# A change to a kernel

A Trainium2 kernel in Tile. Each change is traced through the code before it is run; then its result is given, and at the end why.

## The inputs

From the reference program:

~~~python
D_MODEL = 1024
BATCH = 1
SEQ = 256
DEPTH = 2
HEAD_DIM_ATTN = 64
N_HEADS_SB = 8
N_HEADS_DIL = 8
WIDTH_SB = N_HEADS_SB * HEAD_DIM_ATTN
WIDTH_DIL = N_HEADS_DIL * HEAD_DIM_ATTN
ATTN_WIDTH = WIDTH_SB + WIDTH_DIL
DIL_CONFIGS = ((128, 1), (512, 4), (2048, 16))
Q_BLOCK = 128
NUM_BUCKETS = 32
MAX_DISTANCE = 2048
N_HEADS_MLSTM = 8
HEAD_DIM_MLSTM = D_MODEL // N_HEADS_MLSTM
MLSTM_WIDTH = N_HEADS_MLSTM * HEAD_DIM_MLSTM
MLSTM_CHUNK = 128
CONV_WIDTH = 4
FORGET_BIAS_LO = 3.0
FORGET_BIAS_HI = 6.0
D_FF = 2816
N_EVEN = (DEPTH + 1) // 2
N_ODD = DEPTH // 2
EPS = 1e-6
N_EVEN_2 = (DEPTH + 1) // 2
N_ODD_2 = DEPTH // 2
HEAD_DIM = 64
NEG = -1e30
BIG = 1e30
NORM_EPS = 1e-6
N_BUCKETS = 32
MAX_DISTANCE_2 = 1024
N_BIAS_HEADS = 8
NSA_HEADS = 8
NSA_KV_HEADS = 2
NSA_GROUP = NSA_HEADS // NSA_KV_HEADS
CMP_LEN = 32
CMP_STRIDE = 16
CMP_HIDDEN = 256
SLC_BLOCK = 64
SLC_TOPN = 16
NSA_WINDOW = 512
NSA_QBLOCK = 128
MOBA_HEADS = 8
MOBA_BLOCK = 256
MOBA_TOPK = 3
MLA_HEADS = 4
def setup_inputs(seed=0):
    out = dict(first_inputs(seed))
    for name, value in second_inputs(seed + 1).items():
        if name != "x":
            out[name + "_2"] = value
    return out
def setup_inputs(seed=0):
    import zlib
    import numpy as np
    out = dict(_drawn_inputs(seed))
    spreads = {}
    factors = {'mlstm_head_g': 3.473,
     'rel_table_2': 3.129,
     'final_norm_2': 8.362,
     'norm_mix_2': 8.0,
     'norm_ffn_2': 3.498,
     'nsa_pos_k_2': 8.0,
     'nsa_pos_v_2': 8.0,
     'nsa_ck_w1_2': 4.53,
     'nsa_ck_w2_2': 5.074,
     'mla_q_norm_2': 8.0,
     'mla_kv_norm_2': 8.0,
     'mla_w_q_up_2': 3.111,
     'swa_sinks_2': 46.57}
    for name, (base, spread) in spreads.items():
        noise = np.random.default_rng([zlib.crc32(name.encode()), seed]).standard_normal(out[name].shape)
        drawn = base * np.exp(spread * noise) if base else spread * noise
        out[name] = jnp.asarray(drawn.astype(out[name].dtype))
    for name, factor in factors.items():
        out[name] = (out[name] * factor).astype(out[name].dtype)
    return out
~~~

## The kernel

This version passes the check below. Parts that the changes do not touch are left out, as marked.

~~~python
import math
from contextlib import ExitStack
import numpy as np
import concourse.bass as bass
import concourse.tile as tile
from concourse import mybir
import concourse._compat as _compat
def _warn_once_fixed(msg, *args, **kwargs):
    kwargs.pop("level", None)
_compat.warn_once_per_call_stack = _warn_once_fixed
# ... lines 11 to 16 stand in the diff
PSUM = bass.MemoryType.PSUM
T = 256
D = 1024
K = 8
FF = 2816
EPS = 1e-6
NEG = -1e30
def _bucket(dist, max_distance):
    d = np.maximum(dist, 1).astype(np.float32)
    lg = np.log((d / np.float32(16)).astype(np.float32)).astype(np.float32)
    lg = (lg / np.float32(math.log(max_distance / 16)) * np.float32(16)).astype(np.float32)
    return np.where(dist < 16, np.maximum(dist, 0), np.minimum(16 + lg.astype(np.int32), 31))
def _constants():
    c = {}
    i = np.arange(128)
    r, q = i[:, None], i[None, :]
    f = np.float32
# ... lines 34 to 40 stand in the diff
    c["c_sq"] = sq
    u = np.arange(384)
    delta = 255 - u
    oh = np.zeros((32, 2, 384), f)
    add = np.zeros((8, 2, 384), f)
    for j, md in enumerate((2048, 1024)):
        b = _bucket(np.maximum(delta, 0), md)
        oh[b, j, u] = 1.0
        oh[:, j, delta < 0] = 0.0
    cnt = ((delta <= 128).astype(int) + (delta % 4 == 0) + (delta % 16 == 0))
    with np.errstate(divide="ignore"):
        add[:, 0] = np.where((delta < 0) | (cnt == 0), NEG, np.log(np.maximum(cnt, 1)))
    add[:, 1] = np.where(delta < 0, NEG, 0.0)
    c["c_oh"] = oh
    c["c_add"] = add
    z = np.zeros((128, 256), f)
    z[np.arange(256)[None, :] > 128 + i[:, None]] = NEG
    c["c_causal"] = z
    rep = np.zeros((128, 128 + 8), f)
# ... lines 60 to 64 left out
    lc = np.zeros((128, 2, 2, 32), f)
    for j, win in enumerate((512, 128)):
        b = _bucket(np.arange(win), 1024)
        for o, q in enumerate((1, 0)):
            for p in range(128):
                n = np.bincount(b[q * 128 + p + 1:], minlength=32)
                with np.errstate(divide="ignore"):
                    lc[p, j, o] = np.where(n > 0, np.log(np.maximum(n, 1)), NEG)
    c["c_lc"] = lc
    inv = (10000.0 ** (-(np.arange(0, 64, 2, dtype=np.float32)) / np.float32(64))).astype(f)
    ang = (np.arange(T, dtype=f)[:, None] * inv[None, :]).astype(f).T
    rope = np.zeros((64, 2, T), f)
# ... lines 77 to 85 stand in the diff
    def __init__(self, ctx, tc, A):
        self.tc, self.nc, self.A, self.ctx = tc, tc.nc, A, ctx
        self.NR, self.NS = 5, 3
        self.const = ctx.enter_context(tc.tile_pool(name="const", bufs=1))
        self.raw = ctx.enter_context(tc.tile_pool(name="raw", bufs=self.NR))
        self.spl = ctx.enter_context(tc.tile_pool(name="spl", bufs=self.NS))
        self.wk = ctx.enter_context(tc.tile_pool(name="wk", bufs=1))
        self.psum = ctx.enter_context(tc.tile_pool(name="psum", bufs=1, space=PSUM))
# ... lines 94 to 98 left out
        self.srt = None
# ... lines 100 to 104 left out
    def pump(self, defer=False):
        nc = self.nc
        if self.late:
            nc.vector.tensor_tensor(*self.late, OP.subtract)
            self.late = None
        while True:
            moved = False
            if self.n_load < len(self.queue) and self.n_load - self.n_split < self.NR:
                src, a, b = self.queue[self.n_load]
                t = self.raw.tile([128, a, b], FT, name="raw", tag="raw")
                nc.sync.dma_start(t, src)
                self.raws[self.n_load] = t
                self.n_load += 1
                moved = True
            if self.n_split < self.n_load and self.n_split - self.n_used < self.NS:
                src, a, b = self.queue[self.n_split]
                t = self.raws.pop(self.n_split)
                hi = self.spl.tile([128, a, b], FR, name="whi", tag="whi")
                lo = self.spl.tile([128, a, b], FR, name="wlo", tag="wlo")
                self.spls[self.n_split] = (hi, lo)
                self.n_split += 1
                moved = True
                if defer:
                    nc.scalar.activation(hi, t, AF.Copy)
                    self.late = lo, t, hi.bitcast(FT)
                    return
                self.split(hi, lo, t)
            if not moved:
                return
    def get(self, i=0, pump=True):
        if pump or self.late and self.n_split - 1 <= self.n_used + i:
            self.pump()
        return self.spls[self.n_used + i]
    def used(self, pump=True, defer=False):
        self.spls.pop(self.n_used)
        self.n_used += 1
        if pump:
            self.pump(defer)
    def split(self, hi, lo, x):
        self.nc.scalar.activation(hi, x, AF.Copy)
        self.nc.vector.tensor_tensor(lo, x, hi.bitcast(FT), OP.subtract)
    def mm3(self, out, w, wi, x, xi, start, stop):
        mm = self.nc.tensor.matmul
        (wh, wl), (xh, xl) = w, x
        mm(out, wh[wi], xh[xi], start=start, stop=False, skip_group_check=True)
        mm(out, wh[wi], xl[xi], start=False, stop=False, skip_group_check=True)
        mm(out, wl[wi], xh[xi], start=False, stop=stop, skip_group_check=True)
    def mm3s(self, todo, k):
        mm = self.nc.tensor.matmul
        for low in range(2):
            for out, (wh, wl), wi, (xh, xl), first in todo:
                if low:
                    mm(out, wh[:, k, wi], xl[:, k, :], start=False, stop=(k == K - 1), skip_group_check=True)
                else:
                    mm(out, wh[:, k, wi], xh[:, k, :], start=(first and k == 0), stop=False, skip_group_check=True)
                    mm(out, wl[:, k, wi], xh[:, k, :], start=False, stop=False, skip_group_check=True)
    def mm(self, out, w, x, start=True, stop=True):
        self.nc.tensor.matmul(out, w, x, start=start, stop=stop, skip_group_check=True)
    def bank(self, name="pw"):
        return self.psum.tile([128, 512], FT, name=name, tag="w", bufs=4)
    def abank(self, i, name="pa"):
        return self.psum.tile([128, 512], FT, name=name, tag=f"a{i}", bufs=1)
    def acc(self):
        return [self.abank(i, "pacc") for i in range(4)]
    def small(self, name, shape, src):
        t = self.const.tile(shape, FT, name=name)
        self.nc.gpsimd.dma_start(t, src)
        return t
    def bcast_rows(self, src, dims):
        return bass.AP(tensor=src.tensor, offset=src.offset, ap=[[0, 128]] + dims)
    def setup(self):
        nc, A, c = self.nc, self.A, self.const
# ... lines 177 to 181 left out
        ones = c.tile([128, 128], FT, name="ones")
        nc.gpsimd.memset(ones, 1.0)
        self.ones = ones
# ... lines 185 to 188 left out
        ident = c.tile([128, 128], FT, name="ident")
        nc.gpsimd.affine_select(out=ident, in_=ones, pattern=[[1, 128]], compare_op=OP.is_equal, fill=0.0, base=0,
                                channel_multiplier=-1)
        self.ident = ident
        self.x = self.wk.tile([128, K, T], FT, name="x", tag="x")
        nc.scalar.preload_act_table_set("silu_and_others")
        self.free_b = False
        return xin
    def setup_gains(self):
        nc, c = self.nc, self.const
        p = self.bank("pgain")
        nc.tensor.transpose(p[:, 0:96], self.grow, self.ident[0:96, 0:96])
# ... lines 201 to 204 left out
    def setup_late(self):
        nc, A, c = self.nc, self.A, self.const
        rows = {}
        for i, names in enumerate((("ada_b_2", "norm_mix_2", "norm_ffn_2"),
# ... lines 209 to 212 left out
            for name in names:
                v = A[name]
                m = int(np.prod(v.shape)) // 128
                nc.gpsimd.dma_start(t[n:n + m, :], bass.AP(tensor=v.tensor, offset=v.offset, ap=[[128, m], [1, 128]]))
                rows[name] = (i, n, m)
                n += m
            rows[i] = (t, n)
        csq = c.tile([128, 4, 128], FT, name="csq")
        nc.gpsimd.dma_start(csq, A["c_sq"][:, 0:4, :])
# ... lines 222 to 228 stand in the diff
        self.cw2 = c.tile([128, 2, 2, 64], FT, name="cw2")
        for i, n2 in enumerate(("nsa_ck_w2_2", "nsa_cv_w2_2")):
            nc.gpsimd.dma_start(self.cw2[:, i], A[n2][0].rearrange("(k p) d -> p k d", p=128))
# ... lines 232 to 238 stand in the diff
        for i in range(2):
            t, n = rows[i]
            p = self.bank("pprow")
            nc.tensor.transpose(p[:, 0:n], t[0:n, :], self.ident[0:n, 0:n])
# ... lines 243 to 246 left out
        self.cr = c.tile([128, 3, 128], FR, name="csr")
        nc.gpsimd.tensor_copy(self.cr[:, 0, :], self.ident)
# ... lines 249 to 253 left out
        self.gfin = cols("final_norm_2")
        self.cw = cols("mlstm_conv_w").rearrange("p (j m) -> p j m", j=4)
        self.hg = cols("mlstm_head_g")
        self.gq, self.gkv = cols("mla_q_norm_2"), cols("mla_kv_norm_2")
# ... lines 258 to 265 stand in the diff
        gain = self.nxt[0] == "gain"
        if gain:
            self.xh = self.wk.tile([128, K, T], FR, name="xnh")
            self.xl = self.wk.tile([128, K, T], FR, name="xnl")
            self.xn = (self.xh, self.xl)
        def copy(q):
            p = self.abank(q)
            for b in range(2):
                for k in range(2):
                    kk = 2 * q + k
                    nc.tensor.transpose(p[:, k * 256 + b * 128: k * 256 + b * 128 + 128],
                                        xin[:, b, kk * 128:(kk + 1) * 128], self.ident)
# ... lines 278 to 280 left out
            if gain:
                for k in range(2):
                    g = self.g[:, self.nxt[1], 2 * q + k:2 * q + k + 1]
                    nc.scalar.activation(self.xh[:, 2 * q + k, :], p[:, k * 256:(k + 1) * 256], AF.Copy, scale=g)
# ... lines 285 to 295 left out
        self.pump(True)
        for q in (2, 3):
            copy(q)
        self.pump(True)
        self.warm(9)
        for q in (2, 3):
            self.pre_low(q)
        self.pump()
        for q in range(4):
            self.square(self.x[:, 2 * q:2 * q + 2, :], q == 0, q == 3, nc.vector)
    def prepare(self):
        nc, A = self.nc, self.A
        self.strips = {}
        for j, table in ((0, A["rel_bias"]), (1, A["rel_table_2"])):
# ... lines 310 to 329 left out
            for q in range(4):
                p = self.bank("pstrip")
                self.mm(p, self.flip, f[:, 2 * q:2 * q + 2, :])
                nc.scalar.activation(s[:, 2 * q:2 * q + 2, :], p.rearrange("p (h j) -> p h j", h=2), AF.Copy)
            for i in ((0,), (1, 2))[j]:
                if i == 2:
                    nc.gpsimd.affine_select(out=s, in_=s, pattern=[[0, 8], [1, 256]], compare_op=OP.is_gt, fill=NEG,
# ... lines 337 to 341 left out
        nc, A, ap = self.nc, self.A, self.ph
# ... lines 343 to 380 left out
    def rsqrt(self, u, shape):
# ... lines 382 to 385 left out
        stt, tt = nc.vector.scalar_tensor_tensor, nc.vector.tensor_tensor
# ... lines 387 to 390 left out
        stt(t, t, 25.244674682617188, a, op0=OP.add, op1=OP.mult)
        stt(t, t, -42.85636520385742, a, op0=OP.add, op1=OP.mult)
        stt(y, t, 49.0879020690918, y, op0=OP.add, op1=OP.mult)
        return y
    def square(self, src, first, last, eng=None):
        tt = (eng or self.nc.gpsimd).tensor_tensor
# ... lines 397 to 400 left out
        sq = self.wk.tile([128, 512], FT, name="sq", bufs=2)
# ... lines 402 to 406 left out
    def r_cols(self, ps, n=D, s=None):
        v = self.wk.tile([128, 2], FT, name="st_v", bufs=2)
        self.col_sums(ps, self.sums if s is None else s, col=self.ones[:, 0:1])
# ... lines 410 to 414 left out
    def col_sums(self, ps, s, first=True, last=True, col=None):
# ... lines 416 to 419 left out
    def eps_cols(self, ps, v=None):
# ... lines 421 to 425 left out
    def r_rows(self, ps, y, name="rB"):
# ... lines 427 to 429 left out
    def pre_pair(self, q):
# ... lines 431 to 453 left out
        sq = wk.tile([128, 512], FT, name="sq", bufs=2)
# ... lines 455 to 467 left out
    def pre_sums(self, q):
# ... lines 469 to 471 left out
        sq = self.sqs.pop(q)
# ... lines 473 to 485 left out
    def pre_end(self):
# ... lines 487 to 493 left out
        self.rc = self.rsqrt(self.psr[:, 0:2], [128, 2])
# ... lines 495 to 497 left out
        _, l, j, _ = self.nxt
        shift = self.mod[:, l, 24 * j:24 * j + 8]
        xg = self.xg
        for q in range(4):
# ... lines 502 to 508 left out
            for k in (2 * q, 2 * q + 1):
                nc.vector.scalar_tensor_tensor(self.xl[:, k, :], xg[:, k, :], shift[:, k:k + 1],
                                               self.xh[:, k, :].bitcast(FT), op0=OP.add, op1=OP.subtract)
        self.xn = (self.xh, self.xl)
    def moe_prep(self, l):
        nc = self.nc
        self.srow = self.wk.tile([128, D], FT, name="srow", tag="t8a")
        self.srt = self.wk.tile([128, 16], FT, name="srt")
        shift = [self.mod[:, l, 24 + k:25 + k].to_broadcast([128, 128]) for k in range(K)]
        for q in range(2):
            p = self.bank("psrow")
            for k in range(4):
                self.mm(p[:, k * 128:(k + 1) * 128], shift[4 * q + k], self.ident, start=(k == 0))
            nc.scalar.activation(self.srow[:, q * 512:(q + 1) * 512], p, AF.Copy)
# ... lines 523 to 525 left out
        nc.vector.tensor_copy(self.srt, p[:, 0:16])
        nc.scalar.preload_act_table_set("sigmoid_and_others")
# ... lines 528 to 533 left out
    def post_scale(self):
        k, tile = self.post.pop(0)
        self.nc.scalar.activation(self.og[:, k, :], tile, AF.Copy, scale=self.post_g[:, k:k + 1])
    def post_add(self, i, k, tile, scale=True):
        nc, wk = self.nc, self.wk
        if i % 2 == 0:
            self.sqp = wk.tile([128, 512], FT, name="sq", bufs=2) if i else self.ss
# ... lines 541 to 544 left out
        if scale and i < 7 and len(self.post) > 1:
            self.post_scale()
        self.sums = [t[:, o:o + T] for t in (self.ss, self.sqp) for o in (0, T)]
    def post_norm(self, ev=None):
# ... lines 549 to 551 left out
        self.pump(True)
        ps = self.bank("prs")
        self.eps_cols(ps, ev)
        self.col_sums(ps, self.sums, False)
        self.warm(6)
        r = self.p_rows(self.bank("prs"), self.rsqrt(ps[:, 0:2], [128, 2]))
        self.free_b = False
        tt = nc.vector.tensor_tensor
        def mult(q):
            s = slice(2 * q, 2 * q + 2)
            tt(og[:, s, :], og[:, s, :], r[:, None, :].to_broadcast([128, 2, T]), OP.mult)
        for k in range(2):
            tt(og[:, k, :], og[:, k, :], r, OP.mult)
            tt(self.x[:, k, :], og[:, k, :], self.x[:, k, :], OP.add)
        for q in range(4):
# ... lines 567 to 572 left out
            if q < 3:
                s = slice(2 * q + 2, 2 * q + 4)
                tt(self.x[:, s, :], og[:, s, :], self.x[:, s, :], OP.add)
            if q:
                self.pre_sums(q - 1)
# ... lines 578 to 587 stand in the diff
        self.free_b = True
        for k in (2 * q, 2 * q + 1):
            nc.vector.scalar_tensor_tensor(self.x[:, k, :], tiles[k], gate[:, k:k + 1], self.x[:, k, :],
                                           op0=OP.mult, op1=OP.add)
        self.pre_pair(q)
# ... lines 593 to 609 left out
    def ffn(self, l, j):
        with self.tc.tile_pool(name="ff", bufs=1) as fp:
# ... lines 612 to 614 left out
    def _ffn(self, l, j, fp):
# ... lines 616 to 619 left out
        h, ps = {}, {}
        st = {}
        def gate_up(f, which):
            w = self.get()
            p = self.bank(("pg", "pu")[which])
            for m in range(2):
                for k in range(K):
                    self.mm3(p[:, m * 256:(m + 1) * 256], w, (slice(None), k, slice(m * 128, (m + 1) * 128)),
                             xn, (slice(None), k, slice(None)), start=(m == 0 and k == 0), stop=(k == K - 1))
# ... lines 629 to 631 left out
            ps[f, which] = p
# ... lines 633 to 635 left out
        def evac(f):
            g, u = ps.pop((f, 0)), ps.pop((f, 1))
            sg = fp.tile([128, 512], FT, name="sg", bufs=2)
            nc.vector.tensor_tensor(sg.rearrange("p (m t) -> p m t", m=2), g.rearrange("p (m t) -> p m t", m=2),
                                    st["r"][:, None, :].to_broadcast([128, 2, T]), OP.mult)
            nc.scalar.activation(sg, sg, AF.Silu)
            nc.vector.tensor_tensor(sg, sg, u, OP.mult)
            hi = fp.tile([128, 512], FR, name="hh", bufs=2)
            lo = fp.tile([128, 512], FR, name="hl", bufs=2)
            self.split(hi, lo, sg)
            h[f] = (hi, lo)
        def down(f):
            w = self.get()
            hh = h.pop(f)
# ... lines 650 to 655 left out
            for i, (kk, m) in enumerate(order):
                self.mm3(acc[m // 2][:, (m % 2) * 256:(m % 2) * 256 + 256],
                         w, (slice(None), kk, slice(m * 128, (m + 1) * 128)),
# ... lines 659 to 719 left out
        for _ in range(2):
# ... lines 721 to 765 left out
    def fill_out(self, acc, x, r, c, pump=True, order=range(4)):
# ... lines 767 to 777 left out
    def run(self, *gens):
        for g in gens:
            for _ in g:
                pass
# ... lines 782 to 804 left out
    def pv(self, o, h, v, w, first=True):
# ... lines 806 to 853 left out
    def attn0(self):
        nc, wk, tc = self.nc, self.wk, self.tc
        with tc.tile_pool(name="at0", bufs=1) as ap:
# ... lines 857 to 861 left out
            def done(g, j):
                def f(p):
# ... lines 864 to 868 left out
                    else:
                        V[g] = ap.tile([128, 2, 256], FT, name="v", bufs=3)
                        for b in range(2):
                            nc.scalar.activation(V[g][:, b, :], p[:, b * 256:(b + 1) * 256], AF.Copy,
                                                 scale=st["c"][:, b:b + 1])
# ... lines 874 to 877 left out
            first = self.proj_first(xn)
# ... lines 879 to 902 left out
            def sel(h):
# ... lines 904 to 997 left out
    def mlstm(self):
        nc, wk, tc, A = self.nc, self.wk, self.tc, self.A
        with tc.tile_pool(name="ml0", bufs=1) as ap:
# ... lines 1001 to 1003 left out
            turn = iter([1, 0, 2, 3])
            more = self.alt(0, 1)
            def bank():
                i = next(turn, None)
                return more() if i is None else self.abank(i, "pf")
# ... lines 1009 to 1014 left out
            first = self.proj_first(xn)
            rc = self.r_cols(self.abank(2))
# ... lines 1017 to 1134 left out
            scale = 1.0 / math.sqrt(128)
            def s0(h):
                q, k = Q[h // 2][:, 0, h % 2, :], Q[h // 2][:, 1, h % 2, :]
                e = self.bank("pe")
                sel = self.ident[0:8, h:h + 1].to_broadcast([8, 128])
# ... lines 1140 to 1166 left out
            def s2(h):
# ... lines 1168 to 1183 left out
                if a:
                    hs = ap.tile([128, 2, T], FT, name="ml_h", bufs=2)
                    sq = ap.tile([128, 512], FT, name="ml_sq")
# ... lines 1187 to 1191 left out
            def s3(h):
# ... lines 1193 to 1195 left out
                hs, sq = st[j, "h"]
# ... lines 1197 to 1207 left out
            def s4(h):
# ... lines 1209 to 1212 left out
                hs, _ = st.pop((j, "h"))
# ... lines 1214 to 1265 left out
    def ada_finish(self):
        nc = self.nc
        if self.ada_n < 48:
            self.ada_end = 48
            with self.tc.tile_pool(name="adaf", bufs=1) as ap:
# ... lines 1271 to 1292 left out
    def ev(self):
        nc, wk, tc, A = self.nc, self.wk, self.tc, self.A
        with tc.tile_pool(name="ev", bufs=1) as ap:
# ... lines 1296 to 1307 left out
            def done_q(c):
                def f(p):
                    nc.scalar.activation(qk[:, 2 * c:2 * c + 2, :], p.rearrange("p (a t) -> p a t", a=2), AF.Copy,
                                         scale=0.125)
# ... lines 1312 to 1321 left out
            def done_b(g, j):
                def f(p):
                    if j == 0:
                        Q[g] = ap.tile([128, 4, T], FT, name="qkb", bufs=2)
                    if j < 2:
                        nc.scalar.activation(Q[g][:, 2 * j:2 * j + 2, :], p.rearrange("p (a t) -> p a t", a=2), AF.Copy,
                                             scale=(0.125, 1.0)[j])
# ... lines 1329 to 1379 left out
            live = ap.tile([128, 1], FT, name="live")
# ... lines 1381 to 1505 left out
    def low_norm(self, src, nt, g, n, ap, name):
        nc, wk = self.nc, self.wk
        sq = ap.tile([128, nt, T], FT, name=name + "sq")
# ... lines 1509 to 1512 left out
        rc = self.r_cols(self.bank("prs"), n, s=[sq[:, 0, :]])
# ... lines 1514 to 1522 left out
    def od(self):
        nc, wk, tc, A = self.nc, self.wk, self.tc, self.A
        with tc.tile_pool(name="od", bufs=1) as ap:
# ... lines 1526 to 1552 left out
            def done_q(c):
                def f(p):
                    nc.scalar.activation(qk[:, 8 + 2 * c:10 + 2 * c, :], p.rearrange("p (a t) -> p a t", a=2), AF.Copy,
                                         scale=0.125)
# ... lines 1557 to 1569 left out
            def up_q():
                w = self.get()
                qn = self.low["qn"]
                for hp in range(2):
# ... lines 1574 to 1579 left out
                    nc.scalar.activation(qk[:, 2 * hp:2 * hp + 2, :], p.rearrange("p (a t) -> p a t", a=2), AF.Copy,
                                         scale=s192)
# ... lines 1582 to 1593 left out
            def up_kv():
# ... lines 1595 to 1599 left out
                for hp in range(2):
                    p = bank()
                    for a in range(2):
                        h = 2 * hp + a
                        self.mm3(p[:, a * 256:(a + 1) * 256], w, (slice(None), 0, slice(h * 256, h * 256 + 128)),
                                 kvn, (slice(None), 0, slice(None)), start=(a == 0), stop=True)
                    nc.scalar.activation(qk[:, 4 + 2 * hp:6 + 2 * hp, :], p.rearrange("p (a t) -> p a t", a=2), AF.Copy)
                    yield
                for b in range(2):
                    p = bank()
                    wv = [x[:, 0, :].rearrange("p (h c) -> p h c", c=256)[:, :, 128:256] for x in w]
                    self.mm3(p, kvn, (slice(None), 0, slice(b * 128, (b + 1) * 128)), wv,
                             (slice(None), slice(None), slice(None)), start=True, stop=True)
# ... lines 1613 to 1616 left out
            mix = [wk.tile([128, 2, 4, T], FR, name="mixA", tag="t8a")]
# ... lines 1618 to 1639 left out
            def s2(i):
# ... lines 1641 to 1649 left out
                else:
                    h = i - 8
                    if h == 0:
                        mix.append(wk.tile([128, 2, 4, T], FR, name="mixB", tag="xnh"))
# ... lines 1654 to 1658 left out
            self.run(fill)
            self.out_rest(acc, mix, mod=1)
    def plan_moe(self, l):
        A = self.A
# ... lines 1663 to 1670 left out
                self.plan(w[:, 0:2], 2, 1024)
                self.plan(w[:, 2:4], 2, 1024)
    def route(self, ap, also, onehot):
        nc, A = self.nc, self.A
        AX = mybir.AxisListType.X
# ... lines 1676 to 1741 stand in the diff
            if self.srt is None:
                self.moe_prep(l)
# ... lines 1744 to 1767 stand in the diff
            bank = [self.bank() for _ in range(4)]
            def place(e, banks=(1, 1, 2, 3)):
                P = PP[e]
                x = ap.tile([128, K, 512], FR, name="xe", bufs=2)
                for a in range(2):
                    X[e + a] = [x[:, :, i * 256 + a * 128:i * 256 + (a + 1) * 128] for i in range(2)]
                for k in range(K):
                    p = bank[banks[k % 4]]
                    for o, src in ((0, hh), (256, hl)):
                        for b in range(2):
                            self.mm(p[:, o:o + 256], src[:, b, k * 128:(k + 1) * 128],
# ... lines 1779 to 1788 stand in the diff
                PT[e] = ap.tile([128, T], FR, name="PT", bufs=4)
                nc.vector.tensor_scalar(PT[e], p[:, 0:256], io[:, 128:129], None, op0=OP.is_equal)
                WS[e] = ap.tile([128, 1], FT, name="wslot", bufs=4)
                nc.vector.tensor_copy(WS[e], p[:, 256:257])
            def gate_up(e, i):
                for c in range(2):
                    w = self.get(0, False)
                    for k in range(4):
                        self.mm3(bank[i], X[e], (slice(None), 4 * c + k, slice(None)), w, (slice(None), k, slice(None)),
# ... lines 1798 to 1803 stand in the diff
                            self.pump()
# ... lines 1805 to 1812 stand in the diff
                lo = ap.tile([128, 512], FR, name="hel", bufs=2)
                self.split(hi, lo, p)
                H[e] = (hi, lo)
            def down(e):
# ... lines 1817 to 1828 stand in the diff
                    self.used(True, True)
                y = wk.tile([128, 2, D], FR, name="y", tag=("t8a", "t8b")[e % 2])
                yh, yl = y[:, 0], y[:, 1]
                for n in range(2):
                    s = slice(n * 512, (n + 1) * 512)
                    nc.scalar.activation(yh[:, s], ps[n], AF.Copy, scale=WS[e])
                    nc.vector.scalar_tensor_tensor(yl[:, s], ps[n], WS[e], yh[:, s].bitcast(FT), op0=OP.mult,
                                                   op1=OP.subtract)
                Y[e] = (yh, yl)
            def back(e):
                for k in range(K):
                    o = acc[k // 2][:, (k % 2) * 256:(k % 2) * 256 + 256]
                    for i in range(2):
# ... lines 1842 to 1865 stand in the diff
    def overflow(self, l, ap, hh, hl, W, rk, rkT, mxi, acc):
        nc, wk, tc, io, A = self.nc, self.wk, self.tc, self.iota, self.A
        most = nc.values_load(mxi[0:1, 0:1], min_val=0, max_val=T)
        with tc.If(most > 128):
            for e in range(16):
                P = ap.tile([128, 2, 128], FT, name="P2", tag="P", bufs=3)
                nc.vector.scalar_tensor_tensor(P, io[:, None, 0:128].to_broadcast([128, 2, 128]), 128.0,
                                               rk[:, :, e:e + 1].to_broadcast([128, 2, 128]),
                                               op0=OP.add, op1=OP.is_equal)
# ... lines 1875 to 1877 left out
                for k in range(K):
                    p = self.bank("p2")
                    for i, src in enumerate((hh, hl)):
                        for b in range(2):
                            self.mm(p[:, 0:128], src[:, b, k * 128:(k + 1) * 128].bitcast(FT), P[:, b, :],
# ... lines 1883 to 1893 left out
                s = ap.tile([128, 512], FT, name="s2", tag="sge", bufs=2)
# ... lines 1895 to 1897 left out
                for f in range(4):
                    nc.tensor.transpose(p[:, f * 128:(f + 1) * 128], s[:, f * 128:(f + 1) * 128], self.ident)
# ... lines 1900 to 1902 left out
                self.mm(p[:, 0:256], self.ident_r[0:16, e:e + 1].to_broadcast([16, 128]), rkT)
                for b in range(2):
                    self.mm(p[:, 256:257], P[:, b, :], W[:, b, e:e + 1], start=False, stop=(b == 1))
                pt = ap.tile([128, T], FT, name="pt2", tag="hel", bufs=2)
                nc.vector.tensor_scalar(pt, p[:, 0:256], -128.0, io[:, 128:129], op0=OP.add, op1=OP.is_equal)
                ws = ap.tile([128, 1], FT, name="ws2", tag="wslot", bufs=4)
                nc.vector.tensor_copy(ws, p[:, 256:257])
                ps = [self.bank("p2"), self.bank("p2")]
                w = s2[:, 2048:4096].rearrange("p (k c) -> p k c", k=2)
                for c in range(2):
                    nc.sync.dma_start(w, A["moe_w_down_2"][l, e].rearrange("(k p) c -> p k c", p=128)[:, 2 * c:2 * c + 2])
                    for f in range(2):
                        ff = 2 * c + f
                        for n in range(2):
                            self.mm(ps[n], hT[:, ff * 128:(ff + 1) * 128], w[:, f, n * 512:(n + 1) * 512],
                                    start=(ff == 0), stop=(ff == 3))
                y = wk.tile([128, D], FT, name="y2", tag="t8a")
                for n in range(2):
                    nc.scalar.activation(y[:, n * 512:(n + 1) * 512], ps[n], AF.Copy, scale=ws)
# ... lines 1922 to 1926 left out
    def final(self):
        self.store(self.xg, self.rc)
    def store(self, x, r=None):
        nc = self.nc
        i = 0
        for b in range(2):
            for q in range(2):
                p = self.bank("pout")
                for k in range(4):
                    nc.tensor.transpose(p[:, k * 128:(k + 1) * 128], x[:, 4 * q + k, b * 128:(b + 1) * 128], self.ident)
# ... lines 1937 to 1945 left out
def body(tc, A, out, stages=STAGES):
# ... lines 1947 to 1954 left out
    with ExitStack() as ctx:
        P = Prog(ctx, tc, A)
        P.out = out
# ... lines 1958 to 1966 left out
        P.nxt = need[stages[0]]
# ... lines 1968 to 1972 left out
        else:
            with tc.tile_pool(name="ff", bufs=1) as P.fp:
# ... lines 1975 to 1996 left out
_OUTS = [((1, T, D), "float32")]
def kernel(**inputs):
# ... lines 1999 to 2001 left out
    arrays, A = {}, {}
# ... lines 2003 to 2005 left out
        A[name] = nc.dram_tensor(f"in_{name}_dram", a.shape, mybir.dt.from_np(a.dtype), kind="ExternalInput").ap()
    for name, a in _constants().items():
        arrays[name] = a
        A[name] = nc.dram_tensor(name, a.shape, mybir.dt.from_np(a.dtype), kind="ExternalInput").ap()
    shape, dtype = _OUTS[0]
# ... lines 2011 to 2015 left out
~~~

## The check

Each version is built for the chip and then run in the instruction-level simulator with its race detector on. The run must end, and the outputs must be finite and agree with the reference within bounds. A version can fail by a data race, a semaphore race, a deadlock, NaN or inf, wrong values, a read of memory that it has not written, or a refusal by the build. The simulator fills memory that was never written with NaN and refuses most reads of bytes that still belong to an earlier tile. Tile gives a tile its slot at its first write; tiles of one tag take their slots in the order in which the code first writes them, while other ready work may be reordered; a deadlock over slots is found when the kernel is built. The race detector takes semaphore waits and drains, with what follows from them, as order. Queue order serves between TensorE's matmuls and transposes, except in the row-tile case below; on another engine it does not order a compute instruction's write after an earlier compute instruction's read, whatever the distance. It also counts as data races, when nothing orders them, two engines on one PSUM bank and 32-partition quadrant, reads included; two matmuls from different row tiles of one tiling mode into one bank and quadrant; and two Pool instructions in which different Q7 cores both read or both write the same 16 partitions, the cores being counted from each operand's start partition. A wait on an engine's compute instruction covers its earlier compute instructions. Most reads of SBUF or PSUM bytes last written under another tensor's name are refused, padding included.

## Change 1, to the kernel above

~~~diff
--- before.py
+++ after.py
@@ -11,6 +11,7 @@
 _compat.log.warn_once_per_call_stack = _warn_once_fixed
 FT = mybir.dt.float32
 FR = mybir.dt.float32r
+BF = mybir.dt.bfloat16
 I32 = mybir.dt.int32
 AF = mybir.ActivationFunctionType
 OP = mybir.AluOpType
@@ -34,7 +35,7 @@
     sq = np.zeros((128, 6, 128), f)
     sq[:, 0] = np.where(r >= q, -1.0, 0.0)
     sq[:, 1] = -1.0
-    sq[:, 2] = np.where(r < q, 1.0, 0.0)
+    sq[:, 2] = np.where(r < q, 1.0, 0.0) + 1024.0 * (r == q)
     sq[:, 3] = r + q == 127
     sq[:, 4] = np.where(r < q, 0.0, NEG)
     sq[:, 5] = np.where(r <= q, 0.0, NEG)
@@ -77,9 +78,11 @@
     rope[:, 0] = np.concatenate([np.cos(ang), np.cos(ang)])
     rope[:, 1] = np.concatenate([-np.sin(ang), np.sin(ang)])
     c["c_rope"] = rope
-    it = np.zeros((128, 129), f)
+    it = np.zeros((128, 273), f)
     it[:, :128] = np.arange(128)
     it[:, 128] = np.arange(128)
+    it[:, 145:] = 1024 + np.arange(128)
+    it[:, 129:145] = -np.finfo(f).tiny * np.tri(4, k=-1).reshape(1, 16)
     c["c_iota"] = it
     return c
 class Prog:
@@ -222,7 +225,8 @@
         neg = self.wk.tile([128, 2, 128], FT, name="neg", tag="t8a")
         nc.gpsimd.dma_start(neg, A["c_sq"][:, 4:6, :])
         self.csq = csq
-        self.negtri, self.negone, self.tri, self.flip = (csq[:, i, :] for i in range(4))
+        self.negtri, self.negone, _, self.flip = (csq[:, i, :] for i in range(4))
+        self.count = c.tile([128, 2, 128], BF, name="count")
         self.wif = self.small("wif", [128, K, 16], A["mlstm_w_in"][0][:, 4096:4112].rearrange("(k p) c -> p k c", p=128))
         self.bg = self.small("bg", [8, 2], A["mlstm_b_gates"][0].rearrange("(j h) -> h j", j=2))
         self.wng = self.small("wng", [128, K, 24], A["ev_w_in_2"][0][:, 1280:1304].rearrange("(k p) c -> p k c", p=128))
@@ -232,7 +236,7 @@
         self.rep = self.small("rep", [128, 136], A["c_rep"])
         self.rw = self.small("rw", [128, K, 16], A["router_w_2"].rearrange("(k p) e -> p k e", p=128))
         self.rb = self.small("rb", [128, 16], self.bcast_rows(A["router_b_2"], [[1, 16]]))
-        self.iota = self.small("iota", [128, 129], A["c_iota"])
+        self.iota = self.small("iota", [128, 273], A["c_iota"])
         self.dram = self.ctx.enter_context(self.tc.tile_pool(name="dram", bufs=1, space=bass.MemoryType.DRAM))
         yield
         pcol = c.tile([128, 2, 128], FT, name="pcol")
@@ -258,8 +262,8 @@
         self.pos = pcol[:, 1, rows["nsa_pos_k_2"][1]:rows["nsa_pos_k_2"][1] + 32].rearrange("p (i j) -> p i j", i=2)
         self.ada_c = cols("c_2")
         nc.scalar.activation(self.ada_c, self.ada_c, AF.Silu)
-        self.dn = c.tile([128, 4], FT, name="dn")
-        nc.gpsimd.tensor_scalar(self.dn, self.iota[:, 0:4], -1.0, 4.0, op0=OP.mult, op1=OP.add)
+        nc.gpsimd.tensor_copy(self.count[:, 0, :], csq[:, 2, :])
+        nc.gpsimd.tensor_copy(self.count[:, 1, :], self.ones)
         yield
     def load_x(self, xin):
         nc = self.nc
@@ -578,10 +582,10 @@
         self.pre_sums(3)
         self.pre_end()
         self.pump()
-    def warm(self, n):
+    def warm(self, n, after=None):
         p = self.bank("pwarm")
-        for _ in range(n):
-            self.mm(p[:, 0:128], self.ident, self.ident)
+        for i in range(n):
+            self.mm(p[:, 0:128], self.ident, self.ident if i or after is None else after)
     def mod_pair(self, tiles, l, j, q):
         nc = self.nc
         gate = self.mod[:, l, 24 * j + 16:24 * j + 24]
@@ -1676,66 +1680,63 @@
         def new(name, shape):
             return ap.tile(shape, FT, name="rt_" + name)
         rb, p = self.rb, self.prt
+        tt, stt = nc.vector.tensor_tensor, nc.vector.scalar_tensor_tensor
         aff = new("aff", [128, 2, 16])
         for b in range(2):
-            nc.vector.scalar_tensor_tensor(aff[:, b, :], p[:, b * 16:b * 16 + 16], self.rc[:, b:b + 1], self.srt,
-                                           op0=OP.mult, op1=OP.add)
+            stt(aff[:, b, :], p[:, b * 16:b * 16 + 16], self.rc[:, b:b + 1], self.srt, op0=OP.mult, op1=OP.add)
         nc.scalar.activation(aff, aff, AF.Sigmoid)
-        next(also, None)
-        tt = nc.vector.tensor_tensor
-        bi = new("bi", [128, 8, 4])
+        next(also)
+        tie = self.iota[:, 129:145].rearrange("p (i j) -> p i j", i=4)
+        bi, gs = new("bi", [128, 8, 4]), new("gs", [128, 2, 4])
+        d, n = new("d", [128, 8, 4, 4]), new("n", [128, 8, 4])
+        dg, ng = new("dg", [128, 2, 4, 4]), new("ng", [128, 2, 4])
+        sel = new("sel", [128, 8, 4])
+        def larger(n, x, d, g):
+            tt(d, x[:, :, None, :].to_broadcast([128, g, 4, 4]), x[:, :, :, None].to_broadcast([128, g, 4, 4]),
+               OP.subtract)
+            next(also)
+            tt(d, d, tie[:, None].to_broadcast([128, g, 4, 4]), OP.is_gt)
+            nc.vector.tensor_reduce(n, d, axis=AX, op=OP.add)
         tt(bi.rearrange("p (b g) i -> p b (g i)", b=2), aff, rb[:, None, :].to_broadcast([128, 2, 16]), OP.add)
-        dn = self.dn
-        dnb = dn[:, None, :].to_broadcast([128, 8, 4])
-        def first(x, n, m, eq, v):
-            nc.vector.tensor_reduce(m, x, axis=AX, op=OP.max)
-            next(also, None)
-            tt(eq, x, m[:, :, None].to_broadcast([128, n, 4]), OP.is_equal)
-            tt(eq, eq, dn[:, None, :].to_broadcast([128, n, 4]), OP.mult)
-            nc.vector.tensor_reduce(v, eq, axis=AX, op=OP.max)
-            next(also, None)
-            tt(eq, eq, v[:, :, None].to_broadcast([128, n, 4]), OP.is_equal)
-        m1, m2, v1 = new("m1", [128, 8]), new("m2", [128, 8]), new("v1", [128, 8])
-        e1, e2, b2 = new("e1", [128, 8, 4]), new("e2", [128, 8, 4]), new("b2", [128, 8, 4])
-        first(bi, 8, m1, e1, v1)
-        nc.vector.scalar_tensor_tensor(b2, e1, NEG, bi, op0=OP.mult, op1=OP.add)
-        first(b2, 8, m2, e2, v1)
-        gs = new("gs", [128, 2, 4])
-        tt(gs.rearrange("p b g -> p (b g)"), m1, m2, OP.add)
-        gm, gv, ge = new("gm", [128, 2]), new("gv", [128, 2]), new("ge", [128, 2, 4])
-        first(gs, 2, gm, ge, gv)
-        M = new("M", [128, 2, 16])
-        Mv = M.rearrange("p b (g i) -> p (b g) i", g=4)
-        tt(Mv, e1, e2, OP.add)
-        tt(Mv, Mv, ge.rearrange("p b g -> p (b g)")[:, :, None].to_broadcast([128, 8, 4]), OP.mult)
+        larger(n, bi, d, 8)
+        self.warm(8, d[:, 0:8].rearrange("p g i j -> p (g i j)"))
+        stt(sel, n, 1.5, bi, op0=OP.is_lt, op1=OP.mult)
+        nc.vector.tensor_reduce(gs.rearrange("p b g -> p (b g)"), sel, axis=AX, op=OP.add)
+        nc.vector.tensor_scalar(sel, n, 1.5, None, op0=OP.is_lt)
+        larger(ng, gs, dg, 2)
+        M = ap.tile([128, 2, 16], BF, name="rt_M")
+        stt(M.rearrange("p b (g i) -> p (b g) i", g=4),
+            ng.rearrange("p b g -> p (b g)")[:, :, None].to_broadcast([128, 8, 4]), 0.5, sel, op0=OP.is_lt, op1=OP.mult)
+        p = self.bank("prk")
+        tri, ones = self.count[:, 0, :], self.count[:, 1, :]
+        self.mm(p[:, 0:32], tri, M.rearrange("p b e -> p (b e)"), stop=False)
+        self.mm(p[:, 16:32], ones, M[:, 0, :], start=False)
+        for b in range(2):
+            self.mm(p[:, 32:48], ones, M[:, b, :], start=False)
+        cnt = p[:, 0:32].rearrange("p (b e) -> p b e", b=2)
+        onehot(0, cnt)
+        rk = new("rk", [128, 2, 16])
+        nc.vector.tensor_scalar(rk, cnt, -1024.0, -1.0, op0=OP.add, op1=OP.max)
+        self.rk = rk
+        self.run(also)
         W = new("W", [128, 2, 16])
         tt(W, aff, M, OP.mult)
         ws = new("ws", [128, 2])
         nc.vector.tensor_reduce(ws, W, axis=AX, op=OP.add)
         nc.vector.reciprocal(ws, ws)
         tt(W, W, ws[:, :, None].to_broadcast([128, 2, 16]), OP.mult)
-        p = self.bank("prk")
-        self.mm(p[:, 0:16], self.tri, M[:, 0, :])
-        self.mm(p[:, 16:32], self.tri, M[:, 1, :], start=False, stop=False)
-        self.mm(p[:, 16:32], self.ones, M[:, 0, :], start=False)
-        self.mm(p[:, 32:48], self.ones, M[:, 0, :], start=False, stop=False)
-        self.mm(p[:, 32:48], self.ones, M[:, 1, :], start=False)
-        rk = new("rk", [128, 2, 16])
-        nc.vector.scalar_tensor_tensor(rk, p[:, 0:32].rearrange("p (b e) -> p b e", b=2), 1.0, M, op0=OP.add, op1=OP.mult)
-        nc.vector.tensor_scalar(rk, rk, -1.0, None, op0=OP.add)
-        self.rk = rk
-        onehot(0)
-        self.run(also)
         mx = new("mx", [128, 1])
         nc.vector.tensor_reduce(mx, p[:, 32:48], axis=AX, op=OP.max)
         mxi = ap.tile([128, 1], I32, name="rt_mxi")
         nc.vector.tensor_copy(mxi, mx)
-        p = self.bank("prkT")
-        for b in range(2):
-            nc.tensor.transpose(p[0:16, b * 128:(b + 1) * 128], rk[:, b, :], self.ident)
-        rkT = ap.tile([16, T], FR, name="rt_rkT")
-        nc.vector.tensor_copy(rkT, p[0:16, 0:256])
-        return W, rkT, mxi
+        def turned():
+            p = self.bank("prkT")
+            for b in range(2):
+                nc.tensor.transpose(p[0:16, b * 128:(b + 1) * 128], rk[:, b, :], self.ident)
+            rkT = ap.tile([16, T], FR, name="rt_rkT")
+            nc.vector.tensor_copy(rkT, p[0:16, 0:256])
+            return rkT
+        return W, turned, mxi
     def moe(self, l):
         nc, wk, tc = self.nc, self.wk, self.tc
         with tc.tile_pool(name="moe", bufs=1) as ap:
@@ -1744,24 +1745,40 @@
             hh = wk.tile([128, 2, D], FR, name="hh2", tag="xnh")
             hl = wk.tile([128, 2, D], FR, name="hl2", tag="xnl")
             def tokens():
-                for i in range(4):
-                    q, b = divmod(i, 2)
-                    s = slice(q * 512, (q + 1) * 512)
-                    t = ap.tile([128, 512], FT, name="htok", tag="sge", bufs=2)
-                    nc.vector.scalar_tensor_tensor(t, self.pxt[i], self.rc[:, b:b + 1], self.srow[:, s],
+                t = [ap.tile([128, 512], FT, name="htok", tag=g, bufs=2) for g in ("sge", "sge", "hel", "hel")]
+                part = [(divmod(i, 2)[1], slice(i // 2 * 512, i // 2 * 512 + 512)) for i in range(4)]
+                def high(i):
+                    b, s = part[i]
+                    nc.scalar.activation(hh[:, b, s], t[i], AF.Copy)
+                for i in (2, 3):
+                    b, s = part[i]
+                    nc.scalar.activation(t[i], self.pxt[i], AF.Copy, scale=self.rc[:, b:b + 1])
+                    nc.gpsimd.tensor_tensor(t[i], t[i], self.srow[:, s], OP.add)
+                for i in (0, 1):
+                    b, s = part[i]
+                    nc.vector.scalar_tensor_tensor(t[i], self.pxt[i], self.rc[:, b:b + 1], self.srow[:, s],
                                                    op0=OP.mult, op1=OP.add)
-                    nc.scalar.activation(hh[:, b, s], t, AF.Copy)
+                    high(i)
+                    nc.gpsimd.tensor_tensor(hl[:, b, s], t[i], hh[:, b, s].bitcast(FT), OP.subtract)
                     yield
-                    nc.vector.tensor_tensor(hl[:, b, s], t, hh[:, b, s].bitcast(FT), OP.subtract)
-                    yield
+                nc.scalar.preload_act_table_set("silu_and_others")
+                self.pump(True)
+                for i in (2, 3):
+                    high(i)
+                yield
+                for i in (2, 3):
+                    b, s = part[i]
+                    nc.vector.tensor_tensor(hl[:, b, s], t[i], hh[:, b, s].bitcast(FT), OP.subtract)
             also = tokens()
             io = self.iota
             X, PT, WS, H, Y, PP = {}, {}, {}, {}, {}, {}
-            def onehot(e):
-                PP[e] = ap.tile([128, 2, 2, 128], FR, name="P", bufs=3)
-                nc.vector.tensor_tensor(PP[e], io[:, None, None, 0:128].to_broadcast([128, 2, 2, 128]),
-                                        self.rk[:, :, e:e + 2, None].to_broadcast([128, 2, 2, 128]), OP.is_equal)
-            W, rkT, mxi = self.route(ap, also, onehot)
+            def onehot(e, cnt=None):
+                shape = [128, 2, 2, 128]
+                PP[e] = ap.tile(shape, FR, name="P", bufs=3)
+                slot, at = (io[:, 0:128], self.rk) if cnt is None else (io[:, 145:273], cnt)
+                nc.vector.tensor_tensor(PP[e], slot[:, None, None, :].to_broadcast(shape),
+                                        at[:, :, e:e + 2, None].to_broadcast(shape), OP.is_equal)
+            W, turned, mxi = self.route(ap, also, onehot)
             rk = self.rk
             self.srt = None
             acc = self.acc()
@@ -1779,10 +1796,9 @@
                                     P[:, b].rearrange("p e s -> p (e s)"), start=(o == 0 and b == 0), stop=(b == 1))
                     nc.scalar.activation(x[:, k, :], p, AF.Copy)
                     yield
-            def slots(e):
+            def slots(e, p=bank[0]):
                 a = e % 2
                 P = PP[e - a]
-                p = bank[0]
                 self.mm(p[:, 0:256], self.ident_r[0:16, e:e + 1].to_broadcast([16, 128]), rkT)
                 for b in range(2):
                     self.mm(p[:, 256:257], P[:, b, a, :].bitcast(FT), W[:, b, e:e + 1], start=False, stop=(b == 1))
@@ -1798,6 +1814,8 @@
                                  start=(c == 0 and k == 0), stop=(c == 1 and k == 3))
                         if k == 1:
                             next(more, None)
+                            if e == 1 and i == 0:
+                                (slots, turn)[c](0, bank[2 + c])
                             if i == 1 and c == 0:
                                 H[e] = ap.tile([128, 512], FT, name="sge", bufs=2)
                                 nc.scalar.activation(H[e], bank[0], AF.Silu)
@@ -1805,8 +1823,7 @@
                     if i == 1 and c == 1:
                         nc.vector.tensor_tensor(H[e], H[e], bank[1], OP.mult)
                     self.used(True, True)
-            def turn(e):
-                p = bank[1]
+            def turn(e, p=bank[1]):
                 for f in range(4):
                     nc.tensor.transpose(p[:, f * 128:(f + 1) * 128], H[e][:, f * 128:(f + 1) * 128], self.ident)
                 hi = ap.tile([128, 512], FR, name="heh", bufs=2)
@@ -1817,12 +1834,12 @@
                 ps = bank[2:4]
                 for c in range(2):
                     w = self.get(0, False)
-                    for f in range(2):
-                        for n in range(2):
-                            ff = 2 * c + f
-                            self.mm3(ps[n], H[e], (slice(None), slice(ff * 128, (ff + 1) * 128)),
-                                     w, (slice(None), f, slice(n * 512, (n + 1) * 512)), start=(ff == 0), stop=(ff == 3))
-                        if f == 0:
+                    for i in range(4):
+                        f, n = divmod(i, 2)[::1 - 2 * c]
+                        ff = 2 * c + f
+                        self.mm3(ps[n], H[e], (slice(None), slice(ff * 128, (ff + 1) * 128)),
+                                 w, (slice(None), f, slice(n * 512, (n + 1) * 512)), start=(ff == 0), stop=(ff == 3))
+                        if i == 1:
                             if e < 15:
                                 (slots, turn)[c](e + 1)
                             self.pump()
@@ -1842,24 +1859,24 @@
                         self.mm(o, Y[e][i][:, k * 128:(k + 1) * 128], PT[e],
                                 start=(e == 0 and k % 2 == 0 and i == 0), stop=(e == 15 and i == 1))
             self.run(place(0, (0, 1, 2, 3)))
+            rkT = turned()
             onehot(2)
             self.pump()
-            for e in range(18):
+            for e in range(17):
                 if e < 16:
                     if e % 2 == 0:
                         more = place(e + 2) if e + 2 < 16 else iter(())
                     gate_up(e, 0)
-                if e >= 2:
+                if 2 <= e < 16:
                     back(e - 2)
                 if e < 16:
                     gate_up(e, 1)
                     if e % 2 == 0 and e + 4 < 16:
                         onehot(e + 4)
-                if e == 0:
-                    slots(0)
-                    turn(0)
-                elif e <= 16:
+                if 0 < e <= 16:
                     down(e - 1)
+            for e in (14, 15):
+                back(e)
             self.pump()
             self.overflow(l, ap, hh, hl, W, rk, rkT, mxi, acc)
             self.mod_add(self.tiles(acc), l, 1)
~~~

### Trace

1. Hunks in order.
- `BF` is added.
- `sq[:, 2]` gains 1024 on its diagonal.
- `c_iota` widens from 129 to 273 columns: ties at 129:145, 1024+slot at 145:273.
- `self.tri` and `self.dn` go. `self.count`, bf16 [128,2,128] in the const pool, comes, written by two Pool copies.
- `warm` gains an `after` operand.
- `route` gets pairwise ranking, a bf16 `M`, a merged count in bank `prk`, and a deferred `turned()` that takes bank `prkT`.
- `tokens` spreads four `htok` tiles over tags `sge` and `hel` and moves work to Pool and ScalarE.
- `onehot` may read counts in PSUM.
- `slots` and `turn` take a bank argument, and `gate_up` calls them for expert 0.
- `down` reorders its products.
- The main loop becomes 17 trips, with `rkT = turned()` after the first `place`.

2. Constants. Is the count encoding exact? `self.mm(p[:, 0:32], tri, M...)` gives 1024·M[q] plus the earlier selections. 1024, 1 and 0 are exact in bf16, and sums accumulate in fp32. A selected token has 1024+rank and an unselected one at most 255. `io[:, 145:273]` holds 1024..1151, so only selected tokens with rank below 128 match. `rk` is `max(cnt-1024, -1)`: the rank, or -1. This closes.

3. Who writes `count`? `nc.gpsimd.tensor_copy(self.count[:, 0, :], csq[:, 2, :])` and the copy from `self.ones` both stand in `setup_late`, with SBUF on both sides. Slice `csq[:, 2, :]` is inside the loaded `A["c_sq"][:, 0:4, :]`. Any other user of `self.tri` would be in left-out lines; the printed ones show none.

4. Ties. `larger` forms d[i,j] = x_j - x_i and tests it against `tie[i,j]`, which is -tiny for j<i and -0 otherwise. Equal values give 0 > -tiny for an earlier j and 0 > -0 false for a later one, so the lower index wins, as it did with `dn`. `n < 1.5` keeps two members. `ng < 0.5` keeps one group. The group sum adds two biased scores and two zeros, which equals m1+m2. Values agree.

5. Generator trips. `tokens` yields after i=0, after i=1, and after the two late `high` calls: three. `next(also)` runs once after the sigmoid and once in each of two `larger` calls: three. No StopIteration arises, and `self.run(also)` finishes the last two subtractions. The new Pool instructions in `tokens` read `t[i]`, `srow` and `hh`, all SBUF; the PSUM read of `pxt[2]` and `pxt[3]` is on ScalarE, not on Pool, which the Trainium skill's PSUM page bars from PSUM. Each Pool instruction reads its operands on the same partitions it writes.

6. Bank `prk`. The first matmul, with start, clears the bits of the bank and writes 0:32. `p[:, 16:32]` then adds the ones product. For 32:48 the first write finds clear bits and overwrites, and the second adds. That matches the accumulation rule on the skill's PSUM page. `onehot(0, cnt)` has one PSUM input and one SBUF input on VectorE, which is legal.

7. PSUM slots of tag `w`. `bank()` makes `tag="w", bufs=4`. Who holds the four at each point? In `route`, `pwarm` and `prk` are first written; `prk` has its last reader in `tensor_reduce(mx, p[:, 32:48], ...)`. Those are released without needing later code. `prkT` is no longer written here, because `turned` is only defined.
Next, `bank = [self.bank() for _ in range(4)]` names four more tiles of tag `w`.

8. First writes after that. `self.run(place(0, (0, 1, 2, 3)))` runs k=0..7 with `p = bank[banks[k % 4]]`. At k=0 bank[0] is written, at k=1 bank[1], at k=2 bank[2], at k=3 bank[3]; k=4..7 revisit them. So all four slots of `w` belong to `bank[0..3]`.
The next line is `rkT = turned()`, whose `p = self.bank("prkT")` is a fifth tile of tag `w`, first written by `nc.tensor.transpose(p[0:16, ...], rk[:, b, :], self.ident)`.

9. Can one of the four be free by then? A tile is released after all its accessors. bank[0] is written again by `gate_up(e, 0)` through `bank[i]` for every e, and by `slots(e + 1)`. bank[1] is used by `gate_up(e, 1)`, `turn` and later `place` trips. bank[2] and bank[3] are `ps = bank[2:4]` in every `down`, the last being down(15) at e=16. These are the same tile objects, never renamed. None is released before the loop is nearly over.

10. Does that later work need `prkT`? `slots` has `self.mm(p[:, 0:256], self.ident_r[0:16, e:e + 1]..., rkT)`, and `rkT` comes from `nc.vector.tensor_copy(rkT, p[0:16, 0:256])`, which reads `prkT`. slots(0, bank[2]) at e=1 therefore waits for the transposes. The transposes wait for a slot from bank[0..3]. bank[2] is released only after slots(0), down(0) and all that follow. For bank[0], slots(1) reads `rkT` as well. For bank[1], gate_up(15, 1) needs X[15], and its later `turn` and weight queue follow the same TensorE code. bank[3] waits for down(15), which uses WS and H after `slots`. The cycle is closed on every choice.

11. Could reordering save it by putting the transposes before `place(0)`? `rk` is ready earlier, but tiles of one tag are first written in code order, and all four `bank` tiles precede `prkT`. Could tags `a0`..`a3` serve? `bank` does not use them. In the earlier code the `prkT` allocation stood inside `route`, ahead of `place`, so it was released before bank[3] needed a slot. The move is what makes the cycle.

12. Remaining places, briefly. The `htok` tiles on `hel` have their last read in `self.run(also)`, before the first `hel` of `turn`. slots(0, bank[2]) and turn(0, bank[3]) precede down(0), and `place` steps finish their evacuation before each yield. For `y`, Y[14] on `t8a` follows back(12) at e=14, and Y[15] on `t8b` follows back(13) at e=15. `down` with c=1 runs n outermost, with start only at ff=0 and stop at ff=3, so the sums are unchanged. const grows by about 1.1 KB; no total can be formed from the printed lines.

13. Weighing. Arithmetic, generator counts and operand legality close on the printed lines. The one fault is the fifth `w` tile, `prkT`, first written while `bank[0..3]` hold all four slots and their release depends on `rkT`. It is certain on every schedule and should be met while the kernel is built, before any value exists. The forecast is a deadlock over slots.

Verdict before the run: it deadlocks (chance of passing: 4 in 100).

### Result

The version deadlocked.

~~~text
DeadlockException: Deadlock detected!
Tile raw_13880 (needed by I-13881, InstDMACopy from kernel.py::118) is waiting for a slot of tag 'raw' (without tag= or offset=, a tile's tag is its name) of pool 'raw' (bufs=5); all of that tag's slots are held by raw_13017, raw_13119, raw_13246, raw_13431, raw_13791.
Tile prkT_13872 (needed by I-13873, InstMatmult from kernel.py::1735) is waiting for a slot of tag 'w' of pool 'psum' (bufs=4); all of that tag's slots are held by pw_13827, pw_13828, pw_13829, pw_13830.
If the tiles on a line above must be live at the same time, raise bufs= for their tag or give some of them another tag.
  line 2029, in kernel: with tile.TileContext(nc) as tc:
~~~

## Trying a fix

Steps 8 to 10 found this: `prkT_13872` is the fifth tile of tag `w`, and `pw_13827` to `pw_13830` are `bank[0..3]`. `raw_13880` waits likely only behind it. A repair must give the transposes an already held bank; `bank[2]` keeps them after `place`.

~~~diff
--- before.py
+++ after.py
@@ -1730,6 +1730,5 @@
         mxi = ap.tile([128, 1], I32, name="rt_mxi")
         nc.vector.tensor_copy(mxi, mx)
-        def turned():
-            p = self.bank("prkT")
+        def turned(p):
             for b in range(2):
                 nc.tensor.transpose(p[0:16, b * 128:(b + 1) * 128], rk[:, b, :], self.ident)
@@ -1860,5 +1859,5 @@
                                 start=(e == 0 and k % 2 == 0 and i == 0), stop=(e == 15 and i == 1))
             self.run(place(0, (0, 1, 2, 3)))
-            rkT = turned()
+            rkT = turned(bank[2])
             onehot(2)
             self.pump()
~~~

The transposes now write a tile that already owns its slot, so tag `w` needs four slots and no release waits on `rkT`. They follow the evacuation of `bank[2]` at k=6, and the next writer, `place(2)` at k=2, begins with start and follows the copy into `rkT`. No space is added. The remaining risk is a second fault in the larger change or in left-out lines, which no value has tested yet. Chance of passing: 83 in 100.

The patched version passed the check.

The pass confirms the cure: `prkT` no longer asks for a fifth `w` slot; a chip run was not made. The forecast's "no release waits on `rkT`" is false: `slots` reads `rkT` and writes `bank[2]` and `bank[0]`, so their releases still do. `rkT` just needs no such release. The patch makes `place(2)` at k=2 wait for the copy. The try's "must" is too strong: calling `turned()` before `place(0)` would give `prkT` its slot before the `bank` tiles, which was not tested.

## Why change 1 failed

The rule is Tile's: a tile takes its slot at its first write, in code order within its tag, and tag `w` has `bufs=4`. Before the change the transposes and the copy stood inside `route`, ahead of the first writes of the four `bank` tiles, so `prkT` could be drained and released without any of them.

On a chip. The build stops while the instructions are being ordered, so no program exists and nothing reaches a chip.

The trace in hindsight. The forecast was right, by the real cause. Steps 8 to 10 decided it and hold.

Step 10's argument for `bank[1]` leans on TensorE code order and the weight queue. The printed code gives a firmer link: `place(2)` at k=6 writes `bank[2]` after the reads in `slots(0, bank[2])`, and `gate_up(2, 1)`, which writes `bank[1]`, needs what that step puts into `X[2]`.

Step 12's growth of the const pool recounts as 576 + 512 - 32 = 1056 bytes per partition, each tile being padded to 32 bytes. The patched version's pass supports the verdicts of steps 2 to 6 and 12 under this check, with no hunk tested alone. No second fault showed.

To carry over. When a change moves a tile's first write past the first writes of long-lived tiles of the same tag, count the tag's slots at the new place and ask whether every holder's release depends, directly or through other tiles, on the moved tile. If one holder can be released without it, and neither that holder's remaining accesses nor any work they need stands, in a fixed engine order, behind the moved tile's first write or behind an instruction that waits for it, the moved tile can take that slot.
